# A change to a kernel

A Trainium2 kernel in Tile for eight cores. Each change is traced through the code before it is run; then its result is given, and at the end why.

## The inputs

From the reference program:

~~~python
D_MODEL = 1024
BATCH = 1
SEQ = 1024
DEPTH = 1
PLE_DIM = 256
HG_HEADS = 4
HG_DK = 128
HG_DV = 128
HG_KW = HG_HEADS * HG_DK
HG_VW = HG_HEADS * HG_DV
HG_CHUNK = 64
FOX_HEADS = 8
FOX_DH = 64
FOX_W = FOX_HEADS * FOX_DH
FOX_BLOCK = 128
D_FF = ((-(-8 * D_MODEL // 3) + 255) // 256) * 256
EPS = 1e-6
OFF_HG_Q = 0
OFF_HG_F = OFF_HG_Q + HG_KW
OFF_HG_I = OFF_HG_F + HG_KW
OFF_HG_G = OFF_HG_I + HG_VW
OFF_FOX_Q = OFF_HG_G + HG_VW
OFF_FOX_K = OFF_FOX_Q + FOX_W
OFF_FOX_V = OFF_FOX_K + FOX_W
OFF_FOX_F = OFF_FOX_V + FOX_W
OFF_GATE = OFF_FOX_F + FOX_HEADS
IN_COLS = OFF_GATE + 2 * D_MODEL
kernel_name = "hgrn2_fox_gated_hybrid"
_drawn_inputs = setup_float32
def setup_float32(seed: int = 0) -> dict:
    key = jax.random.key(0)
    ks = jax.random.split(key, 24)
    f32 = jnp.float32
    def w(k, shape, fan_in):
        return jax.random.normal(k, shape, f32) * (fan_in ** -0.5)
    def gain(k, shape):
        return 1.0 + 0.02 * jax.random.normal(k, shape, f32)
    return {
        "x": jax.random.normal(ks[0], (BATCH, SEQ, D_MODEL), f32),
        "p": jax.random.normal(ks[1], (DEPTH, BATCH, SEQ, PLE_DIM), f32),
        "norm_mix_g": gain(ks[2], (DEPTH, D_MODEL)),
        "w_in": w(ks[3], (DEPTH, D_MODEL, IN_COLS), D_MODEL),
        "hg_lb_logits": 0.1 * jax.random.normal(ks[4], (DEPTH + 1, HG_KW), f32),
        "hg_onorm_g": gain(ks[5], (DEPTH, HG_DV)),
        "fox_f_bias": jax.random.uniform(ks[6], (DEPTH, FOX_HEADS), f32, minval=1.0, maxval=4.0),
        "fox_q_norm_g": gain(ks[7], (DEPTH, FOX_DH)),
        "fox_k_norm_g": gain(ks[8], (DEPTH, FOX_DH)),
        "w_branch_a": w(ks[9], (DEPTH, HG_VW, D_MODEL), HG_VW),
        "w_branch_b": w(ks[10], (DEPTH, FOX_W, D_MODEL), FOX_W),
        "w_out": w(ks[11], (DEPTH, D_MODEL, D_MODEL), D_MODEL),
        "norm_ffn_g": gain(ks[12], (DEPTH, D_MODEL)),
        "w_ffn_gate": w(ks[13], (DEPTH, D_MODEL, D_FF), D_MODEL),
        "w_ffn_up": w(ks[14], (DEPTH, D_MODEL, D_FF), D_MODEL),
        "w_ffn_down": w(ks[15], (DEPTH, D_FF, D_MODEL), D_FF),
        "norm_ple_g": gain(ks[16], (DEPTH, D_MODEL)),
        "w_ple_gate": w(ks[17], (DEPTH, D_MODEL, D_MODEL), D_MODEL),
        "w_ple_proj": w(ks[18], (DEPTH, PLE_DIM, D_MODEL), PLE_DIM),
    }
def setup_float32(seed=0):
    import zlib
    import numpy as np
    out = dict(_drawn_inputs(seed))
    spreads = {}
    factors = {'norm_mix_g': 5.052,
     'hg_lb_logits': 8.0,
     'hg_onorm_g': 7.57,
     'fox_q_norm_g': 8.0,
     'fox_k_norm_g': 8.0,
     'norm_ffn_g': 14.751,
     'norm_ple_g': 200.0,
     'w_ple_gate': 22.848,
     'p': 8.0,
     'w_ple_proj': 8.0}
    for name, (base, spread) in spreads.items():
        noise = np.random.default_rng([zlib.crc32(name.encode()), seed]).standard_normal(out[name].shape)
        drawn = base * np.exp(spread * noise) if base else spread * noise
        out[name] = __import__('jax').numpy.asarray(drawn.astype(out[name].dtype))
    for name, factor in factors.items():
        out[name] = (out[name] * factor).astype(out[name].dtype)
    return out
def setup_inputs():
    return {k: jnp.asarray(v).astype(jnp.bfloat16) for k, v in setup_float32(0).items()}
~~~

## The kernel

This version passes the check below.

~~~python
import numpy as np
import ml_dtypes
import concourse.bass as bass
import concourse.tile as tile
from concourse import mybir
BF = mybir.dt.bfloat16
FH = mybir.dt.float16
F32 = mybir.dt.float32
U8 = mybir.dt.uint8
AF = mybir.ActivationFunctionType
ALU = mybir.AluOpType
AX = mybir.AxisListType
EPS = 1e-6
def input_shard_spec():
    return {}
def _tables():
    i = np.arange(128)
    s, t = i[:, None], i[None, :]
    neg = -1e30
    idn = np.eye(128, dtype=np.float32)
    mask_n = np.where(t > s, neg, 0.0)
    mask_t = np.where(t < s, neg, 0.0)
    bfc = np.concatenate([idn, mask_n, mask_t], 1).astype(ml_dtypes.bfloat16)
    fhc = idn.astype(np.float16)
    tri = (s <= t).astype(np.float32)
    f32c = np.concatenate([tri, np.ones((128, 128), np.float32)], 1)
    m8 = (s // 16 == t // 16) & (s % 16 < 8) & (t % 16 >= 8)
    d8 = (s // 8 == t // 8) & (s <= t)
    u8c = np.concatenate([m8, d8], 1).astype(np.uint8)
    half = (np.arange(8) >= 4).astype(np.float32).reshape(1, 8)
    return bfc, fhc, f32c, u8c, half
def kernel(tc, ins, outs):
    nc = tc.nc
    V, S, P, T = nc.vector, nc.scalar, nc.gpsimd, nc.tensor
    pid = nc.partition_id()
    half = pid // 4
    oth = ((pid + 4) % 8) // 4
    head = pid % 4
    out = outs[0]
    D = bass.ds
    x = ins["x"][0]
    w_in = ins["w_in"][0]
    bfc_d, fhc_d, f32c_d, u8c_d, half_d = [nc.inline_tensor(a, name=n) for a, n in zip(_tables(), ["c_bf", "c_fh", "c_f32", "c_u8", "c_half"])]
    from contextlib import ExitStack
    st = ExitStack()
    with st:
        const = st.enter_context(tc.tile_pool(name="const", bufs=1))
        ring = st.enter_context(tc.tile_pool(name="ring", bufs=10))
        ps = st.enter_context(tc.tile_pool(name="ps", bufs=1, space=bass.MemoryType.PSUM))
        mix = ExitStack()
        mx = mix.enter_context(tc.tile_pool(name="mix", bufs=1, side="right"))
        early = ExitStack()
        ea = early.enter_context(tc.tile_pool(name="early", bufs=1))
        def psm():
            return ps.tile([128, 512], F32, name="m", tag="m", bufs=6)
        def pst(dt=FH):
            return ps.tile([128, 8, 128], dt, name="t", tag="t", bufs=2)
        bfc = const.tile([128, 384], BF, name="bfc")
        fhc = const.tile([128, 128], FH, name="fhc")
        f32c = const.tile([128, 256], F32, name="f32c")
        u8c = const.tile([128, 256], U8, name="u8c")
        halfc = const.tile([128, 1], F32, name="halfc")
        gainr = const.tile([26, 128], BF, name="gainr")
        gain = const.tile([128, 26], F32, name="gain")
        xo = const.tile([128, 1024], BF, name="xo")
        po = const.tile([128, 256], BF, name="po")
        fqg = const.tile([128, 64], BF, name="fqg")
        fkg = const.tile([128, 64], BF, name="fkg")
        gg = const.tile([128, 64], F32, name="gg")
        fb = const.tile([128, 1], BF, name="fb")
        ong = const.tile([128, 128], BF, name="ong")
        idb, idh = bfc[:, 0:128], fhc[:, :]
        nhalf = const.tile([128, 8], F32, name="nhalf")
        zc = const.tile([128, 1], F32, name="zc")
        V.memset(nhalf[:], -0.5)
        V.memset(zc[:], 0.0)
        wraw = ea.tile([128, 8, 706], BF, name="wraw")
        wv = w_in.rearrange("(k p) c -> p k c", p=128)
        V.memset(wraw[:, :, 321:322], 0.0)
        xs = [ea.tile([128, 1024], BF, name="xt", tag="xt", bufs=8) for _ in range(8)]
        def load_x(i):
            base = (half if i < 4 else oth) * 512 + (i % 4) * 128
            nc.sync.dma_start(out=xs[i][:], in_=x[D(base, 128), :])
        def load_w(eng, o, src, n):
            eng.dma_start(out=wraw[:, :, o : o + n], in_=wv[:, :, D(src, n)])
        sp = nc.sync
        S.dma_start(out=bfc[:], in_=bfc_d[:, :])
        load_x(0)
        S.dma_start(out=gainr[0:8, :], in_=ins["norm_mix_g"][0].rearrange("(k p) -> k p", p=128))
        S.dma_start(out=gainr[24:26, :], in_=ins["hg_lb_logits"][:, D(head * 128, 128)])
        load_w(sp, 0, 2048 + pid * 64, 64)
        load_w(sp, 64, 2560 + pid * 64, 64)
        load_w(sp, 128, 3072 + pid * 64, 64)
        load_w(sp, 192, 1024 + head * 128, 128)
        load_w(sp, 320, 3584 + pid, 1)
        load_w(sp, 322, 1536 + head * 128, 128)
        sp.dma_start(out=fqg[:], in_=ins["fox_q_norm_g"][0:1, :].to_broadcast([128, 64]))
        sp.dma_start(out=fkg[:], in_=ins["fox_k_norm_g"][0:1, :].to_broadcast([128, 64]))
        sp.dma_start(out=fb[:], in_=ins["fox_f_bias"][0:1, D(pid, 1)].to_broadcast([128, 1]))
        load_x(1)
        load_x(2)
        load_x(3)
        for n, k in enumerate(["norm_ffn_g", "norm_ple_g"]):
            sp.dma_start(out=gainr[8 * n + 8 : 8 * n + 16, :], in_=ins[k][0].rearrange("(k p) -> k p", p=128))
        load_w(sp, 578, 512 + head * 128, 128)
        load_w(sp, 450, head * 128, 128)
        load_x(4)
        load_x(5)
        sp.dma_start(out=ong[:], in_=ins["hg_onorm_g"][0:1, :].to_broadcast([128, 128]))
        load_x(6)
        load_x(7)
        pay_a = const.tile([128, 8, 128], FH, name="pay_a")
        pay_b = const.tile([128, 8, 64], FH, name="pay_b")
        rcv_a = const.tile([128, 8, 128], FH, name="rcv_a")
        rcv_b = const.tile([128, 8, 64], FH, name="rcv_b")
        sga = const.tile([128, 2048], FH, name="sga")
        pp = const.tile([128, 1024], FH, name="pp")
        hg = const.tile([128, 8, 128], FH, name="hg")
        def wtile(pieces, pool=None):
            t = (pool or ring).tile([128, 8, 512], BF, name="w", tag="w")
            for dst, src in pieces(t):
                nc.sync.dma_start(out=dst, in_=src)
            return t
        kp = lambda ap: ap.rearrange("(k p) c -> p k c", p=128)
        def w_gu(n, pool=None):
            return wtile(lambda t: [(t[:, :, 0:256], kp(ins["w_ffn_gate"][0][:, n * 256 : n * 256 + 256])), (t[:, :, 256:512], kp(ins["w_ffn_up"][0][:, n * 256 : n * 256 + 256]))], pool)
        def w_dn(n, pool=None):
            m = 4 if n < 5 else 2
            return wtile(lambda t: [(t[:].rearrange("p (k a) c -> p k (a c)", a=2)[:, 0:m, :], kp(ins["w_ffn_down"][0][n * 512 : n * 512 + m * 128, :]))], pool)
        def w_gate(n):
            return wtile(lambda t: [(t[:], kp(w_in[:, 3592 + n * 512 : 4104 + n * 512]))])
        wgate = [w_gate(0), w_gate(1)]
        sp.dma_start(out=halfc[:], in_=half_d[0:1, D(pid, 1)].to_broadcast([128, 1]))
        sp.dma_start(out=f32c[:], in_=f32c_d[:, :])
        sp.dma_start(out=u8c[:], in_=u8c_d[:, :])
        sp.dma_start(out=po[:], in_=ins["p"][0][0][D(pid * 128, 128), :])
        wgate += [w_gate(2), w_gate(3)]
        wpp = wtile(lambda t: [(t[:].rearrange("p a b -> p (a b)")[:, 0:2048].rearrange("p (k c) -> p k c", k=2), kp(ins["w_ple_proj"][0]))])
        sp.dma_start(out=xo[:], in_=x[D(pid * 128, 128), :])
        wbr = [wtile(lambda t, n=n: [(t[:].rearrange("p (k a) c -> p k (a c)", a=2), kp(ins[n][0]))]) for n in ("w_branch_a", "w_branch_b")]
        wout = [wtile(lambda t, n=n: [(t[:], kp(ins["w_out"][0][:, n * 512 : n * 512 + 512]))]) for n in range(2)]
        wgu, wdn = {}, {}
        wgu[0] = w_gu(0)
        V.tensor_copy(fhc[:], bfc[:, 0:128])
        gps = pst(BF)
        T.transpose(gps[:, 0, 0:8], gainr[0:8, :], bfc[0:8, 0:8])
        V.tensor_copy(gain[:, 0:8], gps[:, 0, 0:8])
        wsc = mx.tile([128, 8, 706], FH, name="wsc")
        def scale_w(a, b):
            for k in range(8):
                V.tensor_scalar(wsc[:, k, a:b], wraw[:, k, a:b], gain[:, k : k + 1], None, ALU.mult)
        hT = mx.tile([128, 8, 1024], FH, name="hT")
        qx = mx.tile([128, 8, 64], FH, name="qx")
        kx = mx.tile([128, 8, 64], FH, name="kx")
        vv = mx.tile([128, 8, 192], FH, name="vv")
        vf = mx.tile([128, 8, 65], FH, name="vf")
        gs = mx.tile([128, 4, 128], FH, name="gs")
        lgl = mx.tile([128, 8], F32, name="lgl")
        qT = mx.tile([67, 1024], FH, name="qT")
        kT = mx.tile([67, 1024], FH, name="kT")
        ss = mx.tile([128, 8], F32, name="ss")
        rs = mx.tile([128, 8], F32, name="rs")
        rq = mx.tile([128, 8, 2], F32, name="rq")
        def stat(i):
            S.activation(pp[:], xs[i][:], AF.Square, scale=1.0 / 32, accum_out=ss[:, i : i + 1])
            P.tensor_scalar(rs[:, i : i + 1], ss[:, i : i + 1], EPS, None, ALU.add)
            P.tensor_tensor(out=rs[:, i : i + 1], in0=rs[:, i : i + 1], in1=nhalf[:, 0:1], op=ALU.pow)
        def norm(i):
            xn = ea.tile([128, 1024], FH, name="xn", tag="xn", bufs=2)
            V.tensor_scalar(xn[:], xs[i][:], rs[:, i : i + 1], None, ALU.mult)
            tp = pst()
            for k in range(8):
                T.transpose(tp[:, k, :], xn[:, k * 128 : (k + 1) * 128], idh)
            sl = hT[:, :, i * 128 : (i + 1) * 128]
            if i % 2:
                S.copy(sl, tp[:])
            else:
                V.tensor_copy(sl, tp[:])
        def proj(i):
            pa = psm()
            n = 450 if i < 4 else 321
            for k in range(8):
                T.matmul(pa[:, 0:n], hT[:, k, i * 128 : (i + 1) * 128], wsc[:, k, 0:n], start=(k == 0), stop=(k == 7))
            for h in range(2):
                j2 = mx.tile([128, 64], FH, name="j2", tag="j2", bufs=2)
                S.activation(j2[:], pa[:, h * 64 : h * 64 + 64], AF.Square, scale=0.125, accum_out=rq[:, i, h : h + 1])
            P.tensor_scalar(rq[:, i, :], rq[:, i, :], EPS, None, ALU.add)
            P.tensor_tensor(out=rq[:, i, :], in0=rq[:, i, :], in1=nhalf[:, 0:2], op=ALU.pow)
            S.copy(vv[:, i, :], pa[:, 128:320])
            if i < 4:
                S.activation(gs[:, i, :], pa[:, 322:450], AF.Sigmoid)
            V.tensor_scalar(lgl[:, i : i + 1], pa[:, 320:321], fb[:], None, ALU.add)
            V.scalar_tensor_tensor(qx[:, i, :], pa[:, 0:64], rq[:, i, 0:1], gg[:], ALU.mult, ALU.mult)
            V.tensor_scalar(kx[:, i, :], pa[:, 64:128], rq[:, i, 1:2], None, ALU.mult)
            if i < 4:
                V.tensor_tensor(out=gs[:, i, :], in0=gs[:, i, :], in1=pa[:, 322:450], op=ALU.mult)
        def fox_t(lh):
            o = half if lh == 0 else oth
            tp = pst()
            for i in range(4):
                T.transpose(tp[0:64, i, :], qx[:, lh * 4 + i, :], idh)
                T.transpose(tp[0:64, 4 + i, :], kx[:, lh * 4 + i, :], idh)
            V.tensor_copy(qT[0:64, D(o * 512, 512)].rearrange("p (i t) -> p i t", i=4), tp[0:64, 0:4, :])
            V.tensor_copy(kT[0:64, D(o * 512, 512)].rearrange("p (i t) -> p i t", i=4), tp[0:64, 4:8, :])
            V.tensor_copy(vf[:, D(o * 4, 4), 0:64], vv[:, lh * 4 : lh * 4 + 4, 0:64])
        lb = const.tile([128, 2], F32, name="lb")
        ldif = const.tile([128, 1], F32, name="ldif")
        noml = const.tile([128, 1], F32, name="noml")
        for i in range(2):
            stat(i)
        norm(0)
        scale_w(0, 192)
        scale_w(192, 450)
        V.tensor_tensor(out=gg[:], in0=fqg[:], in1=fkg[:], op=ALU.mult)
        V.tensor_scalar(gg[:], gg[:], 0.125, None, ALU.mult)
        norm(1)
        proj(0)
        stat(2)
        stat(3)
        norm(2)
        proj(1)
        norm(3)
        stat(4)
        proj(2)
        scale_w(578, 706)
        scale_w(450, 578)
        gps = pst(BF)
        T.transpose(gps[:, 0, 0:26], gainr[:], bfc[0:26, 0:26])
        V.tensor_copy(gain[:, 8:26], gps[:, 0, 8:26])
        V.tensor_tensor(out=ldif[:], in0=gain[:, 24:25], in1=gain[:, 25:26], op=ALU.subtract)
        S.activation(lb[:, 0:1], ldif[:], AF.Sigmoid)
        S.activation(lb[:, 1:2], ldif[:], AF.Sigmoid, scale=-1.0)
        V.tensor_scalar(noml[:], lb[:, 1:2], -1.0, None, ALU.mult)
        proj(3)
        stat(5)
        Bo = mx.tile([128, 513], F32, name="Bo")
        B2 = mx.tile([128, 513], F32, name="B2")
        ko = mx.tile([128, 512], FH, name="ko")
        ke = mx.tile([128, 512], FH, name="ke")
        sg = mx.tile([128, 512], F32, name="sg")
        sq = mx.tile([128, 512], FH, name="sq")
        qs = mx.tile([128, 512], FH, name="qs")
        qe = mx.tile([128, 512], FH, name="qe")
        k2 = mx.tile([128, 512], FH, name="k2")
        dec = mx.tile([128, 4], F32, name="dec")
        kn = mx.tile([128, 4, 128], FH, name="kn")
        kn2 = mx.tile([128, 3, 128], FH, name="kn2")
        kv = mx.tile([128, 384], F32, name="kv")
        Ss = [mx.tile([128, 128], F32, name="S%d" % j) for j in range(4)]
        Sb = [mx.tile([128, 128], BF, name="Sb%d" % j) for j in range(4)]
        X = {w: mx.tile([128, 512], FH, name="X%d" % w) for w in (64, 32, 16, 8)}
        qd = mx.tile([128, 512], BF, name="qd")
        kd = mx.tile([128, 512], BF, name="kd")
        zt = mx.tile([128, 128], FH, name="zt")
        V.memset(zt[:], 0.0)
        V.memset(Bo[:, 0:1], 0.0)
        V.memset(vf[:, :, 64:65], 1.0)
        V.memset(qT[64:67, :], 1.0)
        V.memset(qT[64:65, :], 0.0)
        def dtile():
            return mx.tile([128, 512], F32, name="d", tag="d", bufs=2)
        def win(ap, w):
            return ap.rearrange("p (n w) -> p n w", w=w)
        Bt = Bo[:, 1:513]
        def diff(eng, w, first):
            d = dtile()
            eng.tensor_tensor(out=win(d[:], w), in0=win(Bt, w), in1=Bo[:, first:513:w].unsqueeze(2).to_broadcast([128, 512 // w, w]) if first else Bo[:, 0:512:w].unsqueeze(2).to_broadcast([128, 512 // w, w]), op=ALU.subtract)
            return d
        def H_in():
            pf = psm()
            for k in range(8):
                T.matmul(pf[:], wsc[:, k, 578:706], hT[:, k, 0:512], start=(k == 0), stop=(k == 7))
            S.activation(sg[:], pf[:], AF.Sigmoid)
            pq = psm()
            for k in range(8):
                T.matmul(pq[:], wsc[:, k, 450:578], hT[:, k, 0:512], start=(k == 0), stop=(k == 7))
            S.activation(sq[:], pq[:], AF.Sigmoid)
            V.tensor_tensor(out=qs[:], in0=sq[:], in1=pq[:], op=ALU.mult)
            V.tensor_scalar(ko[:], sg[:], noml[:], lb[:, 1:2], ALU.mult, ALU.add)
            P.tensor_tensor(out=gs[:], in0=gs[:], in1=ong[:].unsqueeze(1).to_broadcast([128, 4, 128]), op=ALU.mult)
            V.tensor_tensor(out=hg[:], in0=hT[:, :, D(head * 128, 128)], in1=gain[:, 0:8].unsqueeze(2).to_broadcast([128, 8, 128]), op=ALU.mult)
        def H_scan():
            tc.keep_in_program_order(S.preload_act_table_set("natural_log_exp_and_others"))
            tc.keep_in_program_order(S.activation(Bo[:, 1:513], sg[:], AF.Ln, scale=lb[:, 1:2], bias=lb[:, 0:1]))
            V.tensor_tensor_scan(Bo[:, 1:513], Bo[:, 1:513], zc[:].to_broadcast([128, 512]), 0.0, ALU.add, ALU.add)
        def H_inter():
            d = diff(P, 128, 0)
            S.activation(qe[:], d[:], AF.Exp)
            V.tensor_tensor(out=qe[:], in0=qe[:], in1=qs[:], op=ALU.mult)
            d = diff(V, 128, 128)
            S.activation(k2[:, 0:384], d[:, 0:384], AF.Exp, scale=-1.0)
            V.tensor_tensor(out=k2[:, 0:384], in0=k2[:, 0:384], in1=ko[:, 0:384], op=ALU.mult)
            V.tensor_tensor(out=dec[:], in0=Bo[:, 128:513:128], in1=Bo[:, 0:512:128], op=ALU.subtract)
            S.activation(dec[:], dec[:], AF.Exp)
        def H_kv():
            tp = pst()
            for j in range(3):
                T.transpose(tp[:, j, :], k2[:, j * 128 : (j + 1) * 128], idh)
            S.copy(kn2[:], tp[:, 0:3, :])
            skv = psm()
            for j in range(3):
                T.matmul(skv[:, j * 128 : (j + 1) * 128], kn2[:, j, :], vv[:, j, 64:192], start=True, stop=True)
            S.copy(kv[:], skv[:, 0:384])
        def H_level(w, eng):
            d = diff(eng, 2 * w, w)
            e3 = win(X[w][:], 2 * w)
            S.activation(e3[:, :, 0:w], win(d[:], 2 * w)[:, :, 0:w], AF.Exp, scale=-1.0)
            S.activation(e3[:, :, w : 2 * w], win(d[:], 2 * w)[:, :, w : 2 * w], AF.Exp)
            V.tensor_tensor(out=e3[:, :, 0:w], in0=e3[:, :, 0:w], in1=win(ko[:], 2 * w)[:, :, 0:w], op=ALU.mult)
            V.tensor_tensor(out=e3[:, :, w : 2 * w], in0=e3[:, :, w : 2 * w], in1=win(qs[:], 2 * w)[:, :, w : 2 * w], op=ALU.mult)
        def H_diag():
            d = diff(V, 8, 4)
            V.tensor_scalar(d[:], d[:], 80.0, -80.0, ALU.min, ALU.max)
            S.activation(qd[:], d[:], AF.Exp)
            S.activation(kd[:], d[:], AF.Exp, scale=-1.0)
            V.tensor_tensor(out=qd[:], in0=qd[:], in1=qs[:], op=ALU.mult)
            V.tensor_tensor(out=kd[:], in0=kd[:], in1=ko[:], op=ALU.mult)
        def gate(n):
            pz = psm()
            for k in range(8):
                T.matmul(pz[:], hg[:, k, :], wgate[n][:, k, :], start=(k == 0), stop=(k == 7))
            (S.copy if n % 2 else V.tensor_copy)(sga[:, n * 512 : n * 512 + 512], pz[:])
        poT = const.tile([128, 2, 128], BF, name="poT")
        def p_proj():
            tp = pst(BF)
            for k in range(2):
                T.transpose(tp[:, k, :], po[:, k * 128 : k * 128 + 128], idb)
            V.tensor_copy(poT[:], tp[:, 0:2, :])
            wppv = wpp[:].rearrange("p a b -> p (a b)")
            for n in range(2):
                pz = psm()
                for k in range(2):
                    T.matmul(pz[:], poT[:, k, :], wppv[:, k * 1024 + n * 512 : k * 1024 + n * 512 + 512], start=(k == 0), stop=(k == 1))
                V.tensor_scalar(pp[:, n * 512 : n * 512 + 512], pz[:], 0.5, None, ALU.mult)
        H_in()
        norm(4)
        stat(6)
        fox_t(0)
        norm(5)
        proj(4)
        stat(7)
        H_scan()
        gate(0)
        norm(6)
        proj(5)
        H_inter()
        norm(7)
        proj(6)
        gate(1)
        H_level(64, P)
        H_kv()
        proj(7)
        early.close()
        ringb = st.enter_context(tc.tile_pool(name="ringb", bufs=3, reuse_waits="tile"))
        lt = mix.enter_context(tc.tile_pool(name="late", bufs=1, side="right", reuse_waits="tile"))
        wgu[1] = w_gu(1)
        wdn[0] = w_dn(0)
        wgu[2] = w_gu(2, ringb)
        wgu[3] = w_gu(3, ringb)
        wdn[1] = w_dn(1, ringb)
        wgu[4] = w_gu(4)
        wgu[5] = w_gu(5)
        wdn[2] = w_dn(2)
        def H_other_a():
            pf = psm()
            for k in range(8):
                T.matmul(pf[:], wsc[:, k, 578:706], hT[:, k, 512:1024], start=(k == 0), stop=(k == 7))
            e2 = lt.tile([128, 512], F32, name="e2")
            S.activation(e2[:], pf[:], AF.Abs)
            S.activation(e2[:], e2[:], AF.Exp, scale=-1.0)
            S.activation(e2[:], e2[:], AF.Ln, bias=1.0)
            V.scalar_tensor_tensor(e2[:], pf[:], 0.0, e2[:], ALU.min, ALU.subtract)
            S.activation(e2[:], e2[:], AF.Exp)
            S.activation(B2[:, 0:512], e2[:], AF.Ln, scale=lb[:, 1:2], bias=lb[:, 0:1])
            V.tensor_scalar(ke[:], e2[:], noml[:], lb[:, 1:2], ALU.mult, ALU.add)
            V.tensor_tensor_scan(B2[:, 0:512], B2[:, 0:512], zc[:].to_broadcast([128, 512]), 0.0, ALU.add, ALU.add)
        def H_other_b():
            e2 = lt.tile([128, 512], FH, name="e2b")
            S.activation(e2[:], B2[:, 0:512], AF.Exp, scale=-1.0, bias=B2[:, 511:512])
            V.tensor_tensor(out=ke[:], in0=ke[:], in1=e2[:], op=ALU.mult)
            tp = pst()
            for j in range(4):
                T.transpose(tp[:, j, :], ke[:, j * 128 : (j + 1) * 128], idh)
            S.copy(kn[:], tp[:, 0:4, :])
            sp = psm()
            for j in range(4):
                T.matmul(sp[:, 0:128], kn[:, j, :], vv[:, 4 + j, 64:192], start=(j == 0), stop=(j == 3))
            V.tensor_scalar(Ss[0][:], sp[:, 0:128], halfc[:], None, ALU.mult)
            P.tensor_copy(Sb[0][:], Ss[0][:])
            for j in range(3):
                V.scalar_tensor_tensor(Ss[j + 1][:], Ss[j][:], dec[:, j : j + 1], kv[:, j * 128 : (j + 1) * 128], ALU.mult, ALU.add)
                P.tensor_copy(Sb[j + 1][:], Ss[j + 1][:])
        sc = lt.tile([128, 512], FH, name="sc")
        def H_scores():
            pA, pB, pC = psm(), psm(), psm()
            T.matmul(pA[:], zt[:], qs[:], start=True, stop=False, skip_group_check=True)
            for j in range(4):
                for w in (64, 32, 16):
                    for i in range(64 // w):
                        a = 2 * w * i
                        kk = j * 128 + a
                        T.matmul(pA[a : a + w, kk + w : kk + 2 * w], X[w][:, kk : kk + w], X[w][:, kk + w : kk + 2 * w], start=False, stop=True, skip_group_check=True)
            for j in range(4):
                c = slice(j * 128, (j + 1) * 128)
                T.matmul(pB[:, c], X[8][:, c], X[8][:, c], start=True, stop=True)
                T.matmul(pC[:, c], kd[:, c], qd[:, c], start=True, stop=True)
            S.copy(sc[:], pA[:])
            v4 = lambda ap: ap.rearrange("p (j t) -> p j t", j=4)
            V.copy_predicated(v4(sc[:]), u8c[:, 0:128].unsqueeze(1).to_broadcast([128, 4, 128]), v4(pB[:]))
            V.copy_predicated(v4(sc[:]), u8c[:, 128:256].unsqueeze(1).to_broadcast([128, 4, 128]), v4(pC[:]))
        ya = lt.tile([128, 512], FH, name="ya")
        def H_out():
            po_ = psm()
            for j in range(4):
                c = slice(j * 128, (j + 1) * 128)
                T.matmul(po_[:, c], sc[:, c], vv[:, j, 64:192], start=True, stop=False)
                T.matmul(po_[:, c], qe[:, c], Sb[j][:], start=False, stop=True)
            sso = lt.tile([128, 4], F32, name="sso")
            for j in range(4):
                junk = lt.tile([128, 128], FH, name="junk", tag="junk", bufs=2)
                S.activation(junk[:, 0:128], po_[:, j * 128 : (j + 1) * 128], AF.Square, scale=128 ** -0.5, accum_out=sso[:, j : j + 1])
            P.tensor_scalar(sso[:], sso[:], EPS, None, ALU.add)
            P.tensor_tensor(out=sso[:], in0=sso[:], in1=nhalf[:, 0:4], op=ALU.pow)
            for j in range(4):
                c = slice(j * 128, (j + 1) * 128)
                V.scalar_tensor_tensor(ya[:, c], po_[:, c], sso[:, j : j + 1], gs[:, j, :], ALU.mult, ALU.mult)
            tp = pst()
            for j in range(4):
                T.transpose(tp[:, j, :], ya[:, j * 128 : (j + 1) * 128], idh)
            V.tensor_copy(pay_a[:, D(half * 4, 4), :], tp[:, 0:4, :])
        kx3 = lt.tile([128, 8, 3], FH, name="kx3")
        P.memset(kx3[:, :, 0:1], 1.0)
        def F_c():
            lg = lt.tile([128, 8], F32, name="lg")
            la = lt.tile([128, 8], F32, name="la")
            le = lt.tile([128, 8], F32, name="le")
            V.tensor_copy(lg[:, D(half * 4, 4)], lgl[:, 0:4])
            V.tensor_copy(lg[:, D(oth * 4, 4)], lgl[:, 4:8])
            V.tensor_scalar(la[:], lg[:], -1.0, None, ALU.mult)
            V.tensor_tensor(out=la[:], in0=la[:], in1=lg[:], op=ALU.max)
            S.activation(la[:], la[:], AF.Exp, scale=-1.0)
            S.activation(la[:], la[:], AF.Ln, bias=1.0)
            V.tensor_scalar(lg[:], lg[:], 0.0, None, ALU.min)
            V.tensor_tensor(out=lg[:], in0=lg[:], in1=la[:], op=ALU.subtract)
            V.memset(le[:, 0:1], 0.0)
            V.tensor_tensor_scan(le[:, 1:8], lg[:, 0:7], zc[:].to_broadcast([128, 7]), 0.0, ALU.add, ALU.add)
            pc = psm()
            T.matmul(pc[:, 0:8], f32c[:, 0:128], lg[:], start=True, stop=False)
            T.matmul(pc[:, 0:8], f32c[:, 128:256], le[:], start=False, stop=True)
            ncs = lt.tile([128, 8], F32, name="ncs")
            V.tensor_scalar(ncs[:], pc[:, 0:8], -1.0, None, ALU.mult)
            V.tensor_copy(kx3[:, :, 1], ncs[:])
            V.tensor_tensor(out=kx3[:, :, 2], in0=ncs[:], in1=kx3[:, :, 1], op=ALU.subtract)
            tp = pst()
            for i in range(8):
                T.transpose(tp[64:67, i, :], kx3[:, i, :], idh)
            V.tensor_copy(kT[64:67, :].rearrange("p (i t) -> p i t", i=8), tp[64:67])
        mm = lt.tile([128, 8, 2], F32, name="mm")
        nm = lt.tile([128, 8], FH, name="nm")
        def F_max(i):
            n = (i + 1) * 128
            nt = (n + 511) // 512
            for b in range(nt):
                c0, c1 = b * 512, min(n, b * 512 + 512)
                sp_ = psm()
                last = b == nt - 1
                T.matmul(sp_[:, 0 : c1 - c0], qT[:, i * 128 : n], kT[:, c0:c1], start=True, stop=not last)
                if last:
                    T.matmul(sp_[:, c1 - c0 - 128 : c1 - c0], idb, bfc[:, 128:256], start=False, stop=True)
                V.reduce_max(mm[:, i, b : b + 1], sp_[:, 0 : c1 - c0], AX.X)
        def F_mrow(h):
            s4 = slice(h * 4, h * 4 + 4)
            if h:
                V.tensor_tensor(out=mm[:, s4, 0], in0=mm[:, s4, 0], in1=mm[:, s4, 1], op=ALU.max)
            V.tensor_scalar(nm[:, s4], mm[:, s4, 0], -1.0, None, ALU.mult)
            tp = pst()
            for i in range(4):
                T.transpose(tp[64:65, i, :], nm[:, h * 4 + i : h * 4 + i + 1], idh)
            V.tensor_copy(qT[64:65, h * 512 : h * 512 + 512].rearrange("p (i t) -> p i t", i=4), tp[64:65, 0:4, :])
        pT = [lt.tile([128, 1024 - 128 * j], FH, name="pT%d" % j) for j in range(8)]
        def F_exp(h, j):
            t0, t1 = max(j * 128, h * 512), h * 512 + 512
            sp_ = psm()
            dg = t0 == j * 128
            T.matmul(sp_[:, 0 : t1 - t0], kT[:, j * 128 : j * 128 + 128], qT[:, t0:t1], start=True, stop=not dg)
            if dg:
                T.matmul(sp_[:, 0:128], idb, bfc[:, 256:384], start=False, stop=True)
            S.activation(pT[j][:, t0 - j * 128 : t1 - j * 128], sp_[:, 0 : t1 - t0], AF.Exp)
        def F_pv(i):
            ov = psm()
            for j in range(i + 1):
                T.matmul(ov[:, 0:65], pT[j][:, (i - j) * 128 : (i - j + 1) * 128], vf[:, j, :], start=(j == 0), stop=(j == i))
            rd = lt.tile([128, 1], F32, name="rd", tag="rd", bufs=3)
            V.reciprocal(rd[:], ov[:, 64:65])
            V.tensor_scalar(pay_b[:, i, :], ov[:, 0:64], rd[:], None, ALU.mult)
        xch = tc.collective(replica_groups=[list(range(8))], shared_outs=[rcv_a[:], rcv_b[:]], sems=2)
        cc = xch.__enter__()
        P.memset(pay_a[:], 0.0)
        H_other_a()
        gate(2)
        fox_t(1)
        F_c()
        H_level(32, V)
        gate(3)
        p_proj()
        for i in range(4):
            F_max(i)
        F_mrow(0)
        H_level(16, P)
        H_other_b()
        for i in range(4, 8):
            F_max(i)
        for j in range(4):
            F_exp(0, j)
        H_level(8, V)
        H_diag()
        F_mrow(1)
        H_scores()
        for j in range(8):
            F_exp(1, j)
        H_out()
        cc.remote_dma_broadcast_einops(rcv_a[:], pay_a[:], remote_sem=cc.sems[0], rearrange="R p S f -> S p R f")
        for i in range(8):
            F_pv(i)
        cc.remote_dma_broadcast_einops(rcv_b[:], pay_b[:], remote_sem=cc.sems[1], rearrange="R p S f -> S p R f")
        cc.wait_inc(cc.sems[0], 16, acquire=[rcv_a[:]])
        cc.wait_inc(cc.sems[1], 16, acquire=[rcv_b[:]])
        xch.__exit__(None, None, None)
        S.activation(sga[:], sga[:], AF.Tanh, scale=0.5)
        mix.close()
        dn = st.enter_context(tc.tile_pool(name="dense", bufs=1, side="right", reuse_waits="tile"))
        ring2 = st.enter_context(tc.tile_pool(name="ring2", bufs=4, side="right", reuse_waits="tile"))
        wgu[6] = w_gu(6, ring2)
        wgu[7] = w_gu(7, ring2)
        wdn[3] = w_dn(3, ring2)
        wgu[8] = w_gu(8, ring2)
        wgu[9] = w_gu(9)
        wdn[4] = w_dn(4)
        wgu[10] = w_gu(10)
        wdn[5] = w_dn(5)
        wple = [wtile(lambda t, n=n: [(t[:], kp(ins["w_ple_gate"][0][:, n * 512 : n * 512 + 512]))]) for n in range(2)]
        yT = dn.tile([128, 8, 128], FH, name="yT")
        yb = dn.tile([128, 8, 64], FH, name="yb")
        def get_a():
            V.tensor_copy(yT[:, 0:4, :], rcv_a[:, D(half * 4, 4), :])
        def get_b():
            V.tensor_copy(yb[:], rcv_b[:])
            tp = pst()
            for a in range(4):
                T.transpose(tp[:, a, :], yb[:, 2 * a : 2 * a + 2, :].rearrange("p h d -> p (h d)"), idh)
            V.tensor_copy(yT[:, 4:8, :], tp[:, 0:4, :])
        mg = dn.tile([128, 1024], FH, name="mg")
        tt = {}
        for b in range(2):
            (get_b if b else get_a)()
            for n in range(2):
                c = slice(n * 512, n * 512 + 512)
                wb = wbr[b][:].rearrange("p (k a) c -> p k (a c)", a=2)
                pu = psm()
                for k in range(4):
                    T.matmul(pu[:], yT[:, 4 * b + k, :], wb[:, k, c], start=(k == 0), stop=(k == 3))
                t = dn.tile([128, 512], F32, name="mt", tag="mt", bufs=4)
                V.scalar_tensor_tensor(t[:], sga[:, b * 1024 + n * 512 : b * 1024 + n * 512 + 512], 1.0, pu[:], ALU.add, ALU.mult)
                if b:
                    V.tensor_tensor(out=mg[:, c], in0=tt[n][:], in1=t[:], op=ALU.add)
                tt[n] = t
        def transposed(src, name, g0=None):
            dt = FH if g0 is None else BF
            o = dn.tile([128, 8, 128], dt, name=name)
            for hh in range(2):
                tp = pst()
                s4 = slice(hh * 4, hh * 4 + 4)
                for k in range(4):
                    T.transpose(tp[:, k, :], src[:, (hh * 4 + k) * 128 : (hh * 4 + k + 1) * 128], idh)
                if g0 is None:
                    (V.tensor_copy if hh == 0 else S.copy)(o[:, s4, :], tp[:, 0:4, :])
                else:
                    V.tensor_tensor(out=o[:, s4, :], in0=tp[:, 0:4, :], in1=gain[:, g0 + hh * 4 : g0 + hh * 4 + 4].unsqueeze(2).to_broadcast([128, 4, 128]), op=ALU.mult)
            return o
        def rstd_of(xf, name):
            s_ = dn.tile([128, 2], F32, name=name)
            r_ = dn.tile([128, 1], F32, name=name + "r")
            j_ = dn.tile([128, 512], FH, name="junk2", tag="junk2", bufs=1)
            for n in range(2):
                S.activation(j_[:], xf[:, n * 512 : n * 512 + 512], AF.Square, scale=1.0 / 32, accum_out=s_[:, n : n + 1])
            P.tensor_scalar(r_[:], s_[:, 0:1], s_[:, 1:2], EPS, ALU.add, ALU.add)
            P.tensor_tensor(out=r_[:], in0=r_[:], in1=nhalf[:, 0:1], op=ALU.pow)
            return r_
        mgT = transposed(mg, "mgT")
        x1 = dn.tile([128, 1024], FH, name="x1")
        for n in range(2):
            c = slice(n * 512, n * 512 + 512)
            pz = psm()
            for k in range(8):
                T.matmul(pz[:], mgT[:, k, :], wout[n][:, k, :], start=(k == 0), stop=(k == 7))
            V.scalar_tensor_tensor(x1[:, c], pz[:], 0.5, xo[:, c], ALU.mult, ALU.add)
        r1 = rstd_of(x1, "r1")
        hfT = transposed(x1, "hfT", 8)
        hid = dn.tile([128, 2816], BF, name="hid")
        hidT = dn.tile([128, 22, 128], BF, name="hidT")
        pd = [psm(), psm()]
        def down(m):
            wv_ = wdn[m][:].rearrange("p (k a) c -> p k (a c)", a=2)
            for k in range(m * 4, min(22, m * 4 + 4)):
                for n in range(2):
                    T.matmul(pd[n][:], hidT[:, k, :], wv_[:, k % 4, n * 512 : n * 512 + 512], start=(k == 0), stop=(k == 21))
        def hid_t(n):
            tp = pst(BF)
            for q in range(2):
                T.transpose(tp[:, q, :], hid[:, n * 256 + q * 128 : n * 256 + q * 128 + 128], idb)
            V.tensor_copy(hidT[:, 2 * n : 2 * n + 2, :], tp[:, 0:2, :])
        for n in range(11):
            pz = psm()
            for k in range(8):
                T.matmul(pz[:], hfT[:, k, :], wgu[n][:, k, :], start=(k == 0), stop=(k == 7))
            sl = dn.tile([128, 256], F32, name="sl", tag="sl", bufs=3)
            S.activation(sl[:], pz[:, 0:256], AF.Silu, scale=r1[:])
            V.scalar_tensor_tensor(hid[:, n * 256 : n * 256 + 256], pz[:, 256:512], r1[:], sl[:], ALU.mult, ALU.mult)
            if n:
                hid_t(n - 1)
            if n >= 3 and n % 2:
                down((n - 3) // 2)
        hid_t(10)
        down(4)
        down(5)
        x2 = dn.tile([128, 1024], FH, name="x2")
        for n in range(2):
            c = slice(n * 512, n * 512 + 512)
            V.tensor_tensor(out=x2[:, c], in0=pd[n][:], in1=x1[:, c], op=ALU.add)
        r2 = rstd_of(x2, "r2")
        hpT = transposed(x2, "hpT", 16)
        P.tensor_scalar(r2[:], r2[:], 0.5, None, ALU.mult)
        oo = [dn.tile([128, 512], BF, name="oo%d" % n) for n in range(2)]
        og = [ring.tile([128, 8, 512], BF, name="w", tag="w") for n in range(2)]
        with tc.collective(replica_groups=[list(range(8))], shared_outs=[og[0][:], og[1][:]], sems=2) as cc:
            for n in range(2):
                c = slice(n * 512, n * 512 + 512)
                pz = psm()
                for k in range(8):
                    T.matmul(pz[:], hpT[:, k, :], wple[n][:, k, :], start=(k == 0), stop=(k == 7))
                sl = dn.tile([128, 512], FH, name="sl2", tag="sl2", bufs=2)
                S.activation(sl[:], pz[:], AF.Tanh, scale=r2[:])
                V.scalar_tensor_tensor(sl[:], sl[:], 1.0, pp[:, c], ALU.add, ALU.mult)
                V.tensor_tensor(out=oo[n][:], in0=sl[:], in1=x2[:, c], op=ALU.add)
                cc.remote_dma_broadcast_einops(og[n][:], oo[n][:], remote_sem=cc.sems[n], repeat="R p f -> S p R f")
            for n in range(2):
                cc.wait_inc(cc.sems[n], 16, acquire=[og[n][:]])
        for n in range(2):
            (nc.sync if n == 0 else S).dma_start(out=out[0].rearrange("(r p) f -> p r f", p=128)[:, :, n * 512 : n * 512 + 512], in_=og[n][:])
~~~

## The check

Each version is built for the chip and then run in the instruction-level simulator with its race detector on. The run must end, and the outputs must be finite and agree with the reference within bounds. A version can fail by a data race, a semaphore race, a deadlock, NaN or inf, wrong values, a read of memory that it has not written, or a refusal by the build. The simulator fills memory that was never written with NaN and refuses most reads of bytes that still belong to an earlier tile. Tile gives a tile its slot at its first write; tiles of one tag take their slots in the order in which the code first writes them, while other ready work may be reordered; a deadlock over slots is found when the kernel is built. The race detector takes semaphore waits and drains, with what follows from them, as order. Queue order serves between TensorE's matmuls and transposes, except in the row-tile case below; on another engine it does not order a compute instruction's write after an earlier compute instruction's read, whatever the distance. It also counts as data races, when nothing orders them, two engines on one PSUM bank and 32-partition quadrant, reads included; two matmuls from different row tiles of one tiling mode into one bank and quadrant; and two Pool instructions in which different Q7 cores both read or both write the same 16 partitions, the cores being counted from each operand's start partition. A wait on an engine's compute instruction covers its earlier compute instructions. Most reads of SBUF or PSUM bytes last written under another tensor's name are refused, padding included.

## Change 1, to the kernel above

~~~diff
--- before.py
+++ after.py
@@ -3,6 +3,7 @@
 import concourse.bass as bass
 import concourse.tile as tile
 from concourse import mybir
+from concourse.replica_groups import PhysicalAddress, get_dma_mask_from_physical, logical_to_physical_core_id
 BF = mybir.dt.bfloat16
 FH = mybir.dt.float16
 F32 = mybir.dt.float32
@@ -630,6 +631,12 @@
         r2 = rstd_of(x2, "r2")
         hpT = transposed(x2, "hpT", 16)
         P.tensor_scalar(r2[:], r2[:], 0.5, None, ALU.mult)
+        def eight(mask):
+            out_mask = 0
+            while out_mask.bit_count() < 8:
+                out_mask |= mask & -mask
+                mask &= mask - 1
+            return out_mask
         oo = [dn.tile([128, 512], BF, name="oo%d" % n) for n in range(2)]
         og = [ring.tile([128, 8, 512], BF, name="w", tag="w") for n in range(2)]
         with tc.collective(replica_groups=[list(range(8))], shared_outs=[og[0][:], og[1][:]], sems=2) as cc:
@@ -642,8 +649,15 @@
                 S.activation(sl[:], pz[:], AF.Tanh, scale=r2[:])
                 V.scalar_tensor_tensor(sl[:], sl[:], 1.0, pp[:, c], ALU.add, ALU.mult)
                 V.tensor_tensor(out=oo[n][:], in0=sl[:], in1=x2[:, c], op=ALU.add)
-                cc.remote_dma_broadcast_einops(og[n][:], oo[n][:], remote_sem=cc.sems[n], repeat="R p f -> S p R f")
-            for n in range(2):
-                cc.wait_inc(cc.sems[n], 16, acquire=[og[n][:]])
-        for n in range(2):
+            for arm in tc.SwitchCoreId([mybir.EngineType.Pool]):
+                rank = arm.logical % 8
+                to = PhysicalAddress.from_phys(logical_to_physical_core_id(arm.logical - rank, arm.node_id_4), node_id=arm.node_id_4)
+                mask = eight(get_dma_mask_from_physical(arm.pa.phys, to.phys))
+                for n in range(2):
+                    cc.remote_dma(og[n][:, rank, :], oo[n][:], remote_sem=cc.sems[n], pid=to.pnc, routing_id=to.rid, dma_engine_mask=mask)
+                if rank == 0:
+                    for n in range(2):
+                        cc.wait_inc(cc.sems[n], 64, acquire=[og[n][:]])
+        with tc.If(pid == 0):
+          for n in range(2):
             (nc.sync if n == 0 else S).dma_start(out=out[0].rearrange("(r p) f -> p r f", p=128)[:, :, n * 512 : n * 512 + 512], in_=og[n][:])
~~~

### Trace

1. The hunks in order.
 - The import adds `PhysicalAddress`, `get_dma_mask_from_physical` and `logical_to_physical_core_id`, used only while the kernel is built.
 - The helper `eight(mask)` keeps the eight lowest set bits of a Python integer.
 - The two `remote_dma_broadcast_einops` calls of the last collective, with their `wait_inc(..., 16, ...)`, go. A `tc.SwitchCoreId` on Pool replaces them: each core sends `oo[0]` and `oo[1]` into `og[n][:, rank, :]` of its group's rank 0, and only rank 0 waits, for 64, on `cc.sems[0]` and `cc.sems[1]`.
 - The two output DMAs move under `tc.If(pid == 0)`. No pool, tag, tile or PSUM bank is added.

2. The helper, by hand. For a mask of 0xFFFF, trip one takes bit 0 and clears it from `mask`, a middle trip takes bit 3, and trip eight takes bit 7, giving 0xFF with `bit_count()` 8. For 0xFF00 the result is 0xFF00. A mask with fewer than eight bits would reach `mask = 0`, after which `mask & -mask` adds nothing and the loop never ends. Whether such a mask occurs depends on `get_dma_mask_from_physical`, which is not printed. The printed lines show no mask that short, so this stays a residual risk only.

3. The addressing. For logical cores 0, 3 and 7, `rank = arm.logical % 8` gives 0, 3 and 7, and `arm.logical - rank` gives 0 each time. All send to the core of logical number 0, in the same group `list(range(8))`. The destination is `og[n][:, rank, :]`, shape [128, 512] in BF; the source `oo[n]` is [128, 512] in BF. No cast is involved. Rank 0 writes column block 0, rank 3 block 3 and rank 7 block 7, so the blocks are disjoint and all eight are filled. The old `repeat="R p f -> S p R f"` put rank R at index R too, so the layout agrees.

4. Does 64 agree with the senders? The Trainium skill, on why a DMA increments its semaphore by 16, states that each participating engine posts a strongly ordered +1 after its own data. The passing broadcast reached 16 with eight senders, so each sender contributed 2 at each receiver. That fits 16 engines shared by eight destinations, one increment per engine.
 With eight engines in the mask, a sender contributes 8. After rank 0's transfer alone the semaphore can hold 8, after four senders 32, after eight 64. The wait for 64 is therefore met only when every engine of every sender has landed. A lower count per transfer would hang and a higher one would let the wait pass early. The exact increment of `remote_dma` is not printed, but the two constants fit one rule.

5. Can different increments meet the wait? `cc.sems[0]` counts only n = 0 transfers and `cc.sems[1]` only n = 1 transfers. Each threshold equals the whole total, so no partial set of senders satisfies it, and the order of arrival is irrelevant. On ranks 1 to 7 nothing arrives. Rank 0 leaves the block only after all its increments, so any clear at the exit follows them.

6. Is there a circular wait? Rank 0 issues both of its own sends before `if rank == 0` reaches the waits. Ranks 1 to 7 issue two sends and pass on. Their sends need rank 0 to have announced that `og` is ready. That announcement belongs to entering `tc.collective`, whose `shared_outs=[og[0][:], og[1][:]]` is unchanged, and it does not depend on the Switch. The waits then depend on peers' matmuls and vector work, which need nothing from rank 0's later code.

7. Does `oo` hold its data when sent? `V.tensor_tensor(out=oo[n][:], ...)` writes each half in the earlier `for n` loop, now before the Switch. The Pool sends name `oo[n][:]`, from which Tile derives the wait on Vector. Both halves now have to be ready before Tile schedules the block. Nothing writes `oo` afterwards, so the absence of a receive wait on ranks 1 to 7 endangers no source bytes.

8. Can the output DMA read `og` early? On rank 0 the readers are SP and Activation while the wait sits on Pool. `acquire=[og[n][:]]` names exactly the tile the DMA reads, so Tile must order those reads behind it; a conditional block is scheduled as a unit. On ranks 1 to 7 `og` is unreceived, and an unguarded DMA would read unreceived bytes there. The guard `tc.If(pid == 0)` keeps those DMAs from executing, and the rank that waits in the eight-core group is also the one with `pid` 0.

9. What of `out` on ranks 1 to 7? Formerly every core wrote the whole result, and now only core 0 writes it. If the check compares every core's copy, seven copies stay unwritten. The lines that collect `out` are not printed. The stated check speaks of the outputs without naming cores; core 0's copy is complete: each n writes 512 columns of all 8 × 128 rows.

10. Slots and space. The `og` tiles keep tag `w` in `ring`, with the same count and order of first use. The ordering against the earlier weight reads still comes from the collective's ownership of `shared_outs`. The space total is unchanged.

11. Weighing. No certain fault follows from the printed lines. The riskiest new access is the output DMA's read of `og` on rank 0, closed by `cc.wait_inc(cc.sems[n], 64, acquire=[og[n][:]])`, since 8 senders × 8 engines is 64. What remains open is whether other cores' `out` is compared, and how the builder takes a receive wait present in one arm only. The forecast is that the version will pass.

Verdict before the run: it passes the check (chance of passing: 69 in 100).

### Result

The version passed the check.

## Why change 1 passed

A near version read memory that it had not written, or went out of bounds:

~~~text
concourse.bass_interp.WorkerFailure: Worker process crashed during simulation: 2 (exit code 1), 3 (exit code 1), 4 (exit code 1), 5 (exit code 1), 7 (exit code 1), 8 (exit code 1)
Worker 2 raised RuntimeError: Attempt to read data for sbuf tensor w_1474 (id: 207) accessed memory that's potentially conflicting with
- w_672 (line 121, id: 121)
(The other workers' errors are in this exception's `raised`, and on stderr.)
~~~

From that version to this one:

~~~diff
--- before.py
+++ after.py
@@ -659,4 +659,5 @@
                     for n in range(2):
                         cc.wait_inc(cc.sems[n], 64, acquire=[og[n][:]])
-        for n in range(2):
+        with tc.If(pid == 0):
+          for n in range(2):
             (nc.sync if n == 0 else S).dma_start(out=out[0].rearrange("(r p) f -> p r f", p=128)[:, :, n * 512 : n * 512 + 512], in_=og[n][:])
~~~

The easiest place to break is the output read of `og` on ranks 1 to 7. For each n, all eight pushes go to rank 0's `og[n][:, rank, :]`, so on the other ranks nobody writes the `og` tiles under their own name; their slots of tag `w` still carry an earlier weight tile's bytes. `with tc.If(pid == 0):` keeps the two `dma_start` calls from running there.

The near version differs only by lacking that guard. Its message shows worker 2 refused when reading `w_1474` because of `w_672`. Only the reads of `og` differ between the versions, and `og` and the weight tiles alone bear the name `w`, so this is an `og` tile over an earlier weight tile. The deciding rule, a refusal to read bytes last written under another tensor's name, comes from the message and the check.

On rank 0 the read is held by `cc.wait_inc(cc.sems[n], 64, acquire=[og[n][:]])`. That call only declares the gain; the later read of `og` does the waiting, and after the join it waits for the largest count over the arms. On rank 0, 64 is all eight senders at eight engines each, consistent with the run ending and passing.

On a chip. No chip run of this version is shown, and a pass in the simulator leaves that open.

The trace in hindsight. The forecast was right, and step 8 decided it: it named the unguarded read on ranks 1 to 7 and the `tc.If(pid == 0)` that stops it. Three phrases fall. Step 5: "Rank 0 leaves the block only after all its increments"; the declaration holds nothing at the end of the block, and the count is waited for by the later reads of `og` and at the kernel's end. On ranks 1 to 7 the join pads the count up to 64, so no wait there hangs. Step 6: "before `if rank == 0` reaches the waits"; by default `wait_inc` executes nothing and holds no engine, so no wait sits there. Step 8: "the wait sits on Pool"; the waiting is done by the later reads of `og`. None of them changes the result. The counts recompute: 8 × 2 = 16 before, 8 × 8 = 64 now. Steps 2, 4, 6 and 9 rested partly on lines left out: the mask, the increment of `remote_dma`, the collective's entry and the collection of `out`. The pass settles, for the simulator, the mask length, the count, core 0's sole output and the wait in one arm.

To carry over. When a broadcast to all cores becomes a gather to one, check every later read of the receive buffer on the cores that no longer receive, and recount the receiver's total on each semaphore: senders times increments per transfer, if each sender makes one transfer there and all have the same increment.
